# One step of a hybrid HGRN and mLSTM layer with adaptive normalization

A Trainium2 kernel in Tile, and a series of changes to it. Each change is traced through the code, then its result is given.

The kernel normalizes token chunks of 128 rows, transposes and modulates them, and keeps them as high and low F32R parts in `hhi` and `hlo`. Weight units are streamed from DRAM through the `raw` and `w8` rings, split into high and low parts, and multiplied by TensorE in `proj_ct` and `proj_tok`, where for the prompt chunks three products accumulate in one PSUM bank. Recurrences, gates and other side work are Python generators in `rec`, which `pump` advances between projection steps. Their results go through DRAM tiles to an output loop that multiplies by `w_out`, adds the residual, and applies the final norm. Pools hand out slots by tag, and the scheduler places the semaphores from the recorded reads and writes of each tile.

## The inputs

The reference program's inputs, by name, type and shape:

~~~text
x_prompt: float32 [1, 2048, 1024]
x_sample: float32 [8, 4, 1024]
c_prompt: float32 [1, 1024]
c_sample: float32 [8, 1024]
state_hgrn: float32 [1, 8, 8, 128, 128]
state_mlstm_C: float32 [1, 8, 4, 256, 256]
state_mlstm_n: float32 [1, 8, 4, 256]
state_mlstm_m: float32 [1, 8, 4]
state_mlstm_conv: float32 [1, 8, 3, 1024]
w_ada: float32 [1, 1024, 3072]
b_ada: float32 [1, 3072]
norm_g: float32 [1, 1024]
w_in: float32 [1, 1024, 7176]
b_in: float32 [1, 7176]
hgrn_lb_logits: float32 [2, 1024]
hgrn_norm_g: float32 [1, 1024]
mlstm_conv_w: float32 [1, 4, 1024]
mlstm_conv_b: float32 [1, 1024]
mlstm_wq: float32 [1, 256, 4, 4]
mlstm_wk: float32 [1, 256, 4, 4]
mlstm_wv: float32 [1, 256, 4, 4]
mlstm_norm_g: float32 [1, 1024]
mlstm_skip: float32 [1, 1024]
w_out: float32 [1, 2048, 1024]
final_g: float32 [1024]
~~~

## The kernel

This version passes the check below. Parts that the changes do not touch are left out, as marked.

~~~python
from collections import deque
from contextlib import ExitStack
import concourse.bass as bass
import concourse.tile as tile
from concourse import mybir
from concourse._compat import with_exitstack
F32 = mybir.dt.float32
F32R = mybir.dt.float32r
I32 = mybir.dt.int32
BF16 = mybir.dt.bfloat16
AF = mybir.ActivationFunctionType
ALU = mybir.AluOpType
PSUM = bass.MemoryType.PSUM
DRAM = bass.MemoryType.DRAM
P = 128
D = 1024
KD = D // P
NPR = 2048
NSEQ = 8
SLEN = 4
NSM = NSEQ * SLEN
SEG = 512
NSEG = NPR // SEG
CH = 128
HC = CH // 2
NCH = SEG // CH
SAMPLED = (2, 1, 0, 3)
HH = 8
HM = 4
DH = 256
EPS = 1e-6
NEG = -1.0e30
LB_MIN = 0.34
XMIN = -43.0
OQ, OF, OI, OZ, OMU, OMZ, OMO, OMI = (1024 * i for i in range(8))
UNITS = {"v": ("v", OI, 0, True), "f": ("f", OF, 0, False), "F": ("f", OF, 1, False), "q": ("q", OQ, 0, False),
         "Q": ("q", OQ, 1, False), "z": ("z", OZ, 0, False), "Z": ("z", OZ, 1, False), "u": ("mu", OMU, 0, False),
         "U": ("mu", OMU, 1, False), "m": ("mz", OMZ, 0, False), "M": ("mz", OMZ, 1, False), "o": ("mo", OMO, 0, True)}
ORDER = (("vfzqFQZuUmMo", "vfqFQzuUZmMo", "vfqFQzuUmMZo", "vfqFQzZuUmMo"),
# ... lines 40 to 42 left out
ACT_SET = "natural_log_exp_and_others"
def bcast_ap(ap, n):
    return bass.AP(tensor=ap.tensor, offset=ap.offset, ap=[[0, n]] + [list(x) for x in ap.ap])
@with_exitstack
def tile_hymba_step(ctx, tc, *args):
    nc = tc.nc
    fl = ctx.enter_context(tc.tile_pool(name="flag", bufs=1))
    flag = fl.tile([1, 1], I32, name="flag")
# ... lines 51 to 55 left out
def hymba_step(ctx, tc, flag, halved, x_prompt, x_sample, c_prompt, c_sample, state_hgrn, state_C, state_n, state_m,
# ... lines 57 to 66 left out
    outc = ctx.enter_context(tc.tile_pool(name="outc", bufs=1))
    dram = ctx.enter_context(tc.tile_pool(name="dram", bufs=1, space=DRAM))
    con = left.enter_context(tc.tile_pool(name="con", bufs=1))
    wk_p = left.enter_context(tc.tile_pool(name="work", bufs=1))
    ring = ctx.enter_context(tc.tile_pool(name="ring", bufs=1, side="right"))
    hpool = right.enter_context(tc.tile_pool(name="hpool", bufs=1, side="right"))
    psr = ctx.enter_context(tc.tile_pool(name="psr", bufs=8, space=PSUM))
    nc.scalar.preload_act_table_set(ACT_SET)
    def act(out, in_, func, bias=0.0, scale=1.0, accum=None):
        kw = {} if accum is None else {"accum_out": accum}
        nc.scalar.activation(out, in_, func, bias=bias, scale=scale, **kw)
    def sigmoid(out, in_, bias=0.0):
        act(out, in_, AF.Exp, scale=-1.0, bias=bias)
        act(out, out, AF.Ln, bias=1.0)
        act(out, out, AF.Exp, scale=-1.0)
    vec, pool, pe, sync = nc.vector, nc.gpsimd, nc.tensor, nc.sync
    def stack_k(t, src, scale=None):
        hi, lo = t[0:NSM], t[NSM:2 * NSM]
        if scale is None:
# ... lines 86 to 90 left out
        act(t[2 * NSM:4 * NSM], t[0:2 * NSM], AF.Copy)
    def stack_v(t, src):
        act(t[0:NSM], src, AF.Copy)
        act(t[NSM:2 * NSM], src, AF.Copy)
        vec.tensor_tensor(t[2 * NSM:3 * NSM], src, t[0:NSM].bitcast(F32), op=ALU.subtract)
        vec.tensor_tensor(t[3 * NSM:4 * NSM], src, t[0:NSM].bitcast(F32), op=ALU.subtract)
    def pscale(out, in_, sc):
        pool.tensor_scalar(out, in_, sc, 0.0, op0=ALU.mult, op1=ALU.add)
    def ps_tile(nm="r"):
        return psr.tile([P, 512], F32, tag="r", name=nm)
    def M(nm, w=SEG + NSM, p=P):
        return wk_p.tile([p, w], F32, tag="M", name=nm, bufs=11)
    def Bt(nm, shape):
        return wk_p.tile(shape, F32, tag="B", name=nm, bufs=9)
    def S2(nm, shape, bufs=6):
        return wk_p.tile(shape, F32, tag="S", name=nm, bufs=bufs)
    def small(nm, shape, bufs=2, dt=F32):
        return wk_p.tile(shape, dt, tag=nm, name=nm, bufs=bufs)
    jp = wk_p.tile([P, P], I32, tag="S", name="jp", bufs=6)
    pool.iota(jp, pattern=[[1, P]], base=0, channel_multiplier=-1)
    ident = outc.tile([P, P], F32, name="ident")
    vec.tensor_scalar(ident, jp, 0.0, None, op0=ALU.is_equal)
    causal = con.tile([P, P], F32, name="causal")
    vec.tensor_scalar(causal, jp, 0.0, None, op0=ALU.is_ge)
    amask = con.tile([P, P], F32, name="amask")
    vec.tensor_scalar(amask, jp, 0.0, NEG, op0=ALU.is_lt, op1=ALU.mult)
    epsc = outc.tile([P, 1], F32, name="epsc")
    vec.memset(epsc, EPS)
    one0 = con.tile([P, 3], F32, name="one0")
    vec.memset(one0, 0.0)
    vec.memset(one0[:, 0:1], 1.0)
    onesm = con.tile([P, P], F32, name="onesm")
    vec.memset(onesm, 1.0 / P)
    def onehot(n, g, nm):
# ... lines 125 to 127 left out
        hi = con.tile([P, n], F32, name=nm)
# ... lines 129 to 133 left out
    ohx = con.tile([P, NSEQ], F32, name="ohx")
    vec.tensor_reduce(ohx, oh4.rearrange("p (r b) -> p b r", b=NSEQ), axis=mybir.AxisListType.X, op=ALU.add)
    sel = con.tile([P, 3, NSM], F32, name="sel")
    vec.tensor_reduce(sel[:, 2], ident.rearrange("p (g m) -> p m g", m=NSM), axis=mybir.AxisListType.X, op=ALU.add)
    quad = con.tile([P, 2], F32, name="quad")
# ... lines 139 to 144 left out
    causal_s = con.tile([NSM, NSEQ, SLEN], F32, name="causal_s")
    vec.tensor_tensor(causal_s, causal[:NSM, :NSM].rearrange("p (s t) -> p s t", t=SLEN),
                      oh4[:NSM, :NSEQ, None].to_broadcast([NSM, NSEQ, SLEN]), op=ALU.mult)
    amask_s = con.tile([NSM, NSM], F32, name="amask_s")
    vec.tensor_scalar(amask_s, causal_s.rearrange("p s t -> p (s t)"), -1.0, -NEG, op0=ALU.add, op1=ALU.mult)
    def reset_mask(t, step, eng):
        eng.memset(t, 1.0)
        eng.memset(t[:, :SEG].rearrange("p (c t) -> p c t", t=step)[:, :, 0:1], 0.0)
        eng.memset(t[:, SEG:].rearrange("p (c t) -> p c t", t=SLEN)[:, :, 0:1], 0.0)
    hmask = con.tile([P, SEG + NSM], BF16, name="hmask")
    reset_mask(hmask, CH if halved else HC, vec)
# ... lines 156 to 159 left out
    def raw_tile():
        return ring.tile([P, D], F32, tag="raw", name="raw", bufs=2 if halved else 3)
    def load_raw(src, c0):
        t = raw_tile().rearrange("p (k m) -> p k m", k=KD)
        sync.dma_start(t, src[:, c0:c0 + P].rearrange("(k p) m -> p k m", p=P))
        return t
    def split(raw, hi, lo, eng=pool):
        act(hi, raw, AF.Copy)
        eng.tensor_tensor(lo, raw, hi.bitcast(F32), op=ALU.subtract)
    class Unit:
        def __init__(self, c0, wide, src=w_in, kept=None, again=False):
            self.c0, self.wide, self.src, self.kept, self.again = c0, wide, src, kept, again
            self.raw = {}
        def load(self, j):
            if not self.again:
                self.raw[j] = load_raw(self.src, self.c0 + P * j)
        def alloc(self):
            if self.wide:
                self.hi = ring.tile([P, KD, 2 * P], F32R, tag="w8", name="whi", bufs=4)
                self.lo = ring.tile([P, KD, 2 * P], F32R, tag="w8", name="wlo", bufs=4)
                self.parts = [x.rearrange("p k m -> p (k m)") for x in (self.hi, self.lo)]
            else:
                t = ring.tile([P, 2, KD, P], F32R, tag="w8", name="w8", bufs=4)
                self.hi, self.lo = t[:, 0], t[:, 1]
                self.parts = [t.rearrange("p a k m -> p (a k m)")]
        def keep(self):
            if self.kept is not None and not self.again:
                for i, x in enumerate(self.parts):
                    sync.dma_start(self.kept[i], x.bitcast(F32))
        def split(self, j, eng):
            if self.again:
                sync.dma_start(self.parts[j].bitcast(F32), self.kept[j])
                return
            c = slice(P * j, P * j + P)
            split(self.raw.pop(j), self.hi[:, :, c], self.lo[:, :, c], eng if self.src is w_in else vec)
    cols = con.tile([P, P], F32, name="cols")
    acol = S2("acol", [P, P])
    pt = ps_tile()
    pe.transpose(pt[:, P:P + 96], arow[:96, :P], ident[:96, :96])
    vec.tensor_copy(acol[:, :96], pt[:, P:P + 96])
    vec.tensor_scalar(acol[:, KD:2 * KD], acol[:, KD:2 * KD], 1.0, None, op0=ALU.add)
    def C(nm, k):
        return cols[:, col[nm] + k:col[nm] + k + 1]
    def C8(nm):
        return cols[:, col[nm]:col[nm] + 8]
    NB = 1 + NSEQ
    sct = S2("sct", [P, KD, 32])
    pool.memset(sct, 0.0)
    sgc = M("sgc", KD * (1 + NSEQ))
    vec.tensor_scalar(sgc, acol[:, 24:96], XMIN, None, op0=ALU.max)
# ... lines 210 to 213 left out
    ML = 32 + NB + 1
    scs = con.tile([P, KD, ML], F32R, name="scs")
    def gate_prep():
        vec.tensor_copy(scs[:, :, :32], sct)
        vec.tensor_tensor(scs[:, :, 32:], sct[:, :, :NB + 1], scs[:, :, :NB + 1].bitcast(F32), op=ALU.subtract)
    rows = M("rows", P)
    off = 0
    col = {}
    row_loads = []
    def load_rows(src, n, nm):
        nonlocal off
        row_loads.append((rows[off:off + n, :P], src))
        col[nm] = off
        off += n
    load_rows(norm_g[0].rearrange("(k p) -> k p", p=P), 8, "norm_g")
# ... lines 229 to 240 left out
    lbw = con.tile([P, 6, KD], F32, name="lbw")
    lb, oml, noml = (con.tile([P, KD], F32, name=n) for n in ("lb", "oml", "noml"))
    def cols_prep():
        pt = ps_tile()
        pe.transpose(pt[:, :P], rows[:, :P], ident)
        vec.tensor_copy(cols, pt[:, :P])
# ... lines 247 to 261 left out
    def flag_prep():
        pt = ps_tile()
        pe.transpose(pt[:1, :P], lbw[:, 5, 0:1], ident)
        vec.tensor_reduce(lbw[0:1, 5, 1:2], pt[:1, :P], axis=mybir.AxisListType.X, op=ALU.min)
        vec.tensor_scalar(flag, lbw[0:1, 5, 1:2], LB_MIN, None, op0=ALU.is_lt)
        yield
    bdw = con.tile([P, 3, KD, 4], F32, name="bdw")
    def bd_fill(dst, n, k, eng):
        eng.tensor_tensor(dst.rearrange("p (g j) -> p g j", j=4), bdw[:, n, k, None, :].to_broadcast([P, 32, 4]),
                          oh4[:, :, None].to_broadcast([P, 32, 4]), op=ALU.mult)
    bdd = dram.tile([P, KD, 2, P], F32, name="bdd")
    gw = M("gw", KD * 36).rearrange("p (k m) -> p k m", k=KD)
    gst = con.tile([P, KD, 100], F32R, name="gst")
    vec.memset(gw, 0.0)
    gb = con.tile([36, 1], F32, name="gb")
# ... lines 277 to 280 left out
    W_T = SEG + NSM
    hhi = hpool.tile([P, KD, W_T + NSM], F32R, name="hhi")
    hlo = hpool.tile([P, KD, W_T + NSM], F32R, name="hlo")
    msh = con.tile([P, KD, 1 + NSEQ], F32, name="msh")
    msc = con.tile([P, KD, 1 + NSEQ], F32, name="msc")
    grow = dram.tile([1 + NSEQ, D], F32, name="grow")
    def x_tiles(s):
        res = [(x_prompt[0, s * SEG + c * CH:s * SEG + (c + 1) * CH], c * CH, CH) for c in range(NCH)]
        if s == 0:
            res.append((x_sample.rearrange("b t d -> (b t) d"), SEG, NSM))
        return res
    def x_load(s, c):
        src, t0, n = x_tiles(s)[c]
        xt = Bt("xt", [P, D])
        sync.dma_start(xt[:n], src)
        return xt, t0, n
    rstd = [con.tile([P, NCH + 1], F32, name=f"rstd{i}") for i in range(2)]
    def x_square(s, c, xt, n):
        ss = small("xss", [P, 2], 4)
        for g in range(2):
            junk = ps_tile("junk")
            act(junk[:n], xt[:n, 512 * g:512 * g + 512], AF.Square, accum=ss[:n, g:g + 1])
        vec.tensor_tensor(rstd[s % 2][:n, c:c + 1], ss[:n, 0:1], ss[:n, 1:2], op=ALU.add)
    def x_rstd(s, c=None, n=P):
        r = rstd[s % 2][:n, :NCH] if c is None else rstd[s % 2][:n, c:c + 1]
        act(r, r, AF.Ln, scale=1.0 / D, bias=epsc[:r.shape[0]])
        act(r, r, AF.Exp, scale=-0.5)
    def x_stats(s):
# ... lines 309 to 314 left out
        x_rstd(s)
    def x_scale(s, c, xt, n):
        pscale(xt[:n], xt[:n], rstd[s % 2][:n, c:c + 1])
    def x_transpose(xt, n, g):
        ps = ps_tile("pxt")
        for q in range(4):
            k = 4 * g + q
            pe.transpose(ps[:, q * CH:q * CH + n], xt[:n, k * P:k * P + P], ident[:n, :n])
        return ps.rearrange("p (q t) -> p q t", q=4)[:, :, :n]
    def x_modulate(xt, t0, n, pss=None, eng=pool, mid=None):
        sts = []
        for g in range(2):
            ps = pss[g] if pss else x_transpose(xt, n, g)
            st = S2("hst", [P, 4, CH])
            for q in range(4):
                k = 4 * g + q
                if n == CH:
                    if g:
                        act(st[:, q], ps[:, q], AF.Identity, scale=msc[:, k, 0:1], bias=msh[:, k, 0:1])
                    else:
                        vec.tensor_scalar(st[:, q], ps[:, q], msc[:, k, 0:1], msh[:, k, 0:1],
                                          op0=ALU.mult, op1=ALU.add)
                else:
                    v = st[:, q, :n].rearrange("p (b t) -> p b t", t=SLEN)
                    vec.tensor_tensor(v, ps[:, q].rearrange("p (b t) -> p b t", t=SLEN),
                                      msc[:, k, 1:, None].to_broadcast([P, NSEQ, SLEN]), op=ALU.mult)
                    vec.tensor_tensor(v, v, msh[:, k, 1:, None].to_broadcast([P, NSEQ, SLEN]), op=ALU.add)
            sts.append((st[:, :, :n], slice(4 * g, 4 * g + 4)))
        if mid:
            mid()
        t = slice(t0, t0 + n)
        for g, (st, ks) in enumerate(sts):
            if g or eng is None:
                act(hhi[:, ks, t], st, AF.Copy)
            else:
                eng.tensor_copy(hhi[:, ks, t], st)
        for st, ks in sts:
            vec.tensor_tensor(hlo[:, ks, t], st, hhi[:, ks, t].bitcast(F32), op=ALU.subtract)
            if n < CH:
                vec.tensor_tensor(hhi[:, ks, W_T:], st, hhi[:, ks, t].bitcast(F32), op=ALU.subtract)
    def sampled(s, i):
        return i == SAMPLED[s]
    def width(smp):
        return W_T if smp else SEG
    def blocks(smp):
        return [(0, W_T // 2), (W_T // 2, W_T // 2)] if smp else [(0, SEG)]
    def toks(smp):
        return [(c, c * CH, CH) for c in range(NCH)] + ([(NCH, SEG, NSM)] if smp else [])
    def fill(junk, n):
        for _ in range(n):
            pe.matmul(junk[:, :P], ident, ident)
    def ada_load(k):
        t = ring.tile([P, 2 * D], F32, tag="w8", name="wada", bufs=4)
        sync.dma_start(t, w_ada[k * P:k * P + P, :2 * D])
        return t
    def ada_rows(step):
        junk, acc = ps_tile("fill"), ps_tile("pada")
        fill(junk, 10)
        w = {k: ada_load(k) for k in range(4)}
        for k in range(KD):
            step(k)
            t = w.pop(k)
            for q in range(4):
                pe.matmul(acc[32 * q:32 * q + 32], sct[:, k], t[:, 512 * q:512 * q + 512], start=(k == 0),
                          stop=(k == KD - 1), skip_group_check=True)
            fill(junk, 5 if k < KD - 1 else 3)
            if k + 4 < KD:
                w[k + 4] = ada_load(k + 4)
        return acc
    def ada_shift_scale(acc):
        r = Bt("arows", [P, 512])
        vec.tensor_copy(r, acc)
        ps = ps_tile("padt")
        for c in range(4):
            pe.transpose(ps[:, c * P:c * P + P], r[:, c * P:c * P + P], ident)
        v = ps.rearrange("p (c q b) -> p q c b", c=4, q=4)
        for x, dst in ((0, msh), (1, msc)):
            vec.tensor_tensor(dst.rearrange("p (g c) b -> p g c b", g=2), v[:, 2 * x:2 * x + 2, :, :NB],
                              acol[:, x * KD:x * KD + KD].rearrange("p (g c) -> p g c", g=2)[:, :, :, None]
                              .to_broadcast([P, 2, 4, NB]), op=ALU.add)
        vec.tensor_tensor(msc, msc, C8("norm_g")[:, :, None].to_broadcast([P, KD, NB]), op=ALU.mult)
    def ada_gate(g, u):
        Q = 2 * P
        gt = S2("gt", [P, 2, Q])
        c = slice(g * Q, g * Q + Q)
        sync.dma_start(gt[:NB, 0], bcast_ap(b_ada[0, 2 * D + g * Q:2 * D + g * Q + Q], NB))
        ps = ps_tile("pgate")
        for k in range(KD):
            for w in (u.hi, u.lo):
                pe.matmul(ps[:ML, :Q], scs[:, k], w[:, k, :], start=(k == 0 and w is u.hi), stop=(k == KD - 1 and w is u.lo))
        yield
        vec.tensor_tensor(gt[:NB, 1], ps[:NB, :Q], gt[:NB, 0], op=ALU.add)
        vec.tensor_tensor(gt[:NB, 1], gt[:NB, 1], ps[32:32 + NB, :Q], op=ALU.add)
        store(grow[:, c], gt[:NB, 1])
        yield
    if halved:
        same = {n: onehot(P // n, n, f"same{n}") for n in (64, 32, 16, 8, 4, 2)}
        hE, hqE = (con.tile([P, SEG + NSM], F32, name=n) for n in ("hE", "hqE"))
    sdr = dram.tile([HH, P, P], F32, name="sdr")
    cdr = dram.tile([HM, P, 2, DH + 2], F32, name="cdr")
    def state():
        return small("Sc", [P, P], 3)
    def state_load(s, h):
        if not s:
            return None
        t = state()
        sync.dma_start(t, sdr[h])
        return t
    mcar = con.tile([HM, 1], F32, name="mcar")
    vec.memset(mcar, 0.0)
    mutail = con.tile([P, KD, 3], F32, name="mutail")
    vec.memset(mutail, 0.0)
    ctail = con.tile([P, KD, 3 + 3 * NSEQ], F32, name="ctail")
    nst = con.tile([P, NSEQ, HM, 2], F32, name="nst")
    chist = con.tile([P, KD, 3 * NSEQ], F32, name="chist")
    atm = [con.tile([P, NCH, CH], F32, name=f"atm{i}") for i in range(2)]
    for a in atm:
        vec.memset(a, 0.0)
    atms = [con.tile([NSM, NSM], F32, name=f"atms{i}") for i in range(2)]
    for a in atms:
        vec.memset(a, 0.0)
    ydr = [dram.tile([2 * D, SEG], F32, name=f"ydr{s}") for s in range(NSEG)]
    yds = dram.tile([2 * D, NSM], F32, name="yds")
    rdr = [dram.tile([HM, width(s == 0)], F32, name=f"rdr{s}") for s in range(NSEG)]
    zcs = con.tile([NSM, 4, HM], F32, name="zcs")
    zq = con.tile([P, 2, HM], F32, name="zq")
    decs = con.tile([P, HM, NSEQ], F32, name="decs")
    ddr = [dram.tile([HM, NCH + NSEQ], F32, name=f"ddr{s}") for s in range(NSEG)]
    def proj_ct(smp, u, evac):
        for b, (t0, n) in enumerate(blocks(smp)):
            ps = ps_tile("pct")
            i = 0
            for k in range(KD):
                for w, h in ((u.hi, hhi), (u.lo, hhi), (u.hi, hlo)):
                    pe.matmul(ps[:, :n], w[:, k, :], h[:, k, t0:t0 + n], start=(i == 0), stop=(i == 3 * KD - 1))
                    i += 1
                if k == 3 and len(blocks(smp)) == 1:
                    yield
            evac(ps, t0, n)
            yield
    def proj_tok(smp, u, evac):
        for c, t0, n in toks(smp):
            ps = ps_tile("ptok")
            i = 0
            for k in range(KD):
                if n == CH:
                    for w, h in ((u.hi, hhi), (u.lo, hhi), (u.hi, hlo)):
                        pe.matmul(ps[:, :2 * P], h[:, k, t0:t0 + n], w[:, k, :], start=(i == 0), stop=(i == 3 * KD - 1))
                        i += 1
                else:
                    for w in (u.hi, u.lo):
                        pe.matmul(ps[:2 * n, :2 * P], hhi[:, k, SEG:], w[:, k, :], start=(i == 0), stop=(i == 2 * KD - 1))
                        i += 1
            evac(ps, c, n)
            yield
    rec = []
    stores = deque()
    late = deque()
    def pump(n=1):
        for _ in range(n):
            for _ in range(len(stores)):
                d, f = stores.popleft()
                if d:
# ... lines 478 to 480 left out
            for g in list(rec):
                if next(g, "end") == "end":
                    rec.remove(g)
            while late:
                late.popleft()()
    def drain(g=None):
        while rec and (g is None or g in rec):
            pump()
    def store(dst, src):
        stores.append((1, lambda: sync.dma_start(dst, src)))
    def v_masked(v4, vc):
        vx = wk_p.tile([P, NSEQ, P], F32R, tag="B", name="vexp", bufs=9)
        pool.tensor_tensor(vx, v4[:, None, vc].bitcast(F32).to_broadcast([P, NSEQ, P]),
                           ohx[:, :, None].to_broadcast([P, NSEQ, P]), op=ALU.mult)
        return vx
    def hgrn(s, h, d):
        smp = sampled(s, h // 2)
        W = width(smp)
# ... lines 499 to 501 left out
        S = state_load(s, h)
        tn, hq, (v, v4), vc = d["tn"], d["hq"], d["v"], d["vc"]
        G = M("G")
# ... lines 505 to 508 left out
        def decays():
            vec.tensor_tensor_scan(G[:, :W], hmask[:, :W], G[:, :W], 0.0, op0=ALU.mult, op1=ALU.add)
            vec.tensor_copy(mid, g4[:, :, 0, CH // 2 - 1:CH // 2])
            vec.tensor_tensor(g4[:, :, 0], g4[:, :, 0], mid.to_broadcast([P, NCH, CH // 2]), op=ALU.subtract)
            pool.tensor_scalar(tn[:, :W], tn[:, :W], noml[:, h:h + 1], oml[:, h:h + 1], op0=ALU.mult, op1=ALU.add)
# ... lines 514 to 525 left out
        def scaled():
            vec.tensor_tensor(beta[:, :NCH - 1], sm[:, 0:NCH - 1], sm[:, NCH + 1:2 * NCH], op=ALU.mult)
            vec.tensor_tensor(Ep[:, :W], hq[:, :W], Ep[:, :W], op=ALU.mult)
            vec.tensor_tensor(tn[:, :W], tn[:, :W], G[:, :W], op=ALU.mult)
# ... lines 530 to 563 left out
        R = [None] * NCH
# ... lines 565 to 615 left out
    def halves(t, w):
        x = t.rearrange("p (b t) -> p b t", t=w)
        return x, x[:, :, w // 2 - 1:w // 2].to_broadcast(list(x.shape))
    def hgrn_halved(s, h, d):
        smp = sampled(s, h // 2)
        W = width(smp)
# ... lines 622 to 624 left out
        S = state_load(s, h)
        tn, hq, (v, v4), vc = d["tn"], d["hq"], d["v"], d["vc"]
        G = M("G")
# ... lines 628 to 633 left out
        for w in (128, 64, 32, 16, 8, 4, 2, 1):
            e = W if w <= SLEN else SEG
            if w > 1:
                x, ref = halves(G[:, :e], w)
                E = hE[:, :e].rearrange("p (b t) -> p b t", t=w)
# ... lines 639 to 707 left out
        R = [None] * NCH
# ... lines 709 to 739 left out
    def hgrn_out(s, h, po, ops):
        smp = ops is not None
        W = width(smp)
# ... lines 743 to 766 left out
        if smp:
# ... lines 768 to 770 left out
            act(sq, sq, AF.Exp, scale=-0.5)
        def finish():
            vec.tensor_tensor(sz[:, :W], sz[:, :W], y[:, :W], op=ALU.mult)
            vec.scalar_tensor_tensor(y[:, :SEG], pn, C("hg", h), sz[:, :SEG], op0=ALU.mult, op1=ALU.mult)
            if smp:
                vec.scalar_tensor_tensor(ops, ops, C("hg", h), sq, op0=ALU.mult, op1=ALU.mult)
                vec.tensor_tensor(y[:, SEG:W], ops, sz[:, SEG:W], op=ALU.mult)
            y_store(s, h, y, W)
# ... lines 779 to 781 left out
    def y_store(s, k, y, W):
        r = slice(k * P, k * P + P)
        store(ydr[s][r, :], y[:, :SEG])
        if W > SEG:
            store(yds[r, :], y[:, SEG:W])
    def gates(s):
        smp = s == 0
        W = width(smp)
# ... lines 790 to 839 left out
        Z = M("gZ")
# ... lines 841 to 897 left out
    def conv(s, i, j, d):
        smp = sampled(s, i)
        W = width(smp)
# ... lines 901 to 928 left out
    def mlstm_prep(s, i, d):
        smp = sampled(s, i)
        W = width(smp)
# ... lines 932 to 944 left out
        vx = d["vx"] = [wk_p.tile([P, NCH, DH + 2], F32R, tag="B", name=f"vx{a}", bufs=9) for a in range(2)]
# ... lines 946 to 980 left out
    def mlstm(s, i, d):
        last, smp = s == NSEG - 1, sampled(s, i)
        W = width(smp)
# ... lines 984 to 1018 left out
        def mm3(out, a, b, c):
            for q, (x, y) in enumerate(((0, 0), (1, 0), (0, 1))):
                pe.matmul(out[:, :DH + 2], a[:, x], b[y][:, c], start=(q == 0), stop=(q == 2))
# ... lines 1022 to 1087 left out
        def cs_store(b):
            cs = cst.pop(b)
            sync.dma_start(C_s[0, b, i].rearrange("(j p) v -> p j v", p=P), cs[:, :, :DH])
        def kx_make(b):
            kx = small("kx", [P, DH], 2, F32R)
            vec.tensor_scalar(kx, ks.bitcast(F32), ohx[:, b:b + 1], None, op0=ALU.mult)
            return kx
# ... lines 1095 to 1166 left out
    def mlstm_out(s, i, d, num, nums):
        last, smp = s == NSEG - 1, sampled(s, i)
        W = width(smp)
        zc, _ = gd[s]
        xc, szm, (tho, ths) = d["xc"], d["szm"], d["tho"]
        sets = [(num, P, NCH, tho, zc[:, :NCH, 3, i])]
        if smp:
            sets.append((nums, NSM, 1, ths[:NSM, None, :], zcs[:, 3, i:i + 1]))
        for nm, n, nch, og, floor in sets:
            f = small("fin", [P, 4, NCH], 3)
            den, rh, ss, kap = (f[:n, a, :nch] for a in range(4))
            dcol = nm[:n, :, DH]
            vec.scalar_tensor_tensor(den, dcol, -1.0, dcol, op0=ALU.mult, op1=ALU.max)
            vec.tensor_tensor(den, den, floor, op=ALU.max)
            vec.reciprocal(rh, den)
            g = nm[:n, :, :DH]
            vec.tensor_tensor(g, og, g, op=ALU.mult)
            junk = small("st", [P, DH], 2)
            for c in range(nch):
                act(junk[:n], nm[:n, c, :DH], AF.Square, scale=f[:n, 1, c:c + 1], accum=f[:n, 2, c:c + 1])
            act(ss, ss, AF.Ln, scale=1.0 / DH, bias=epsc[:n])
            act(ss, ss, AF.Exp, scale=-0.5)
            def scale(nm=nm, n=n, nch=nch, f=f):
                vec.tensor_tensor(f[:n, 3, :nch], f[:n, 2, :nch], f[:n, 1, :nch], op=ALU.mult)
                for c in range(nch):
                    pscale(nm[:n, c, :DH], nm[:n, c, :DH], f[:n, 3, c:c + 1])
            late.append(scale)
        yield
        yield
        yield
        for j in range(2):
            k = 2 * i + j
            parts = []
            ph = ps_tile("ph")
            for c in range(NCH):
                pe.transpose(ph[:, c * CH:c * CH + CH], num[:, c, j * P:j * P + P], ident)
            parts.append((ph, 0, SEG))
            if smp:
                ph = ps_tile("ph")
                pe.transpose(ph[:, :NSM], nums[:, 0, j * P:j * P + P], ident[:NSM, :NSM])
                parts.append((ph, SEG, NSM))
            xs = M("xs")
            e = M("e")
            sigmoid(e[:, :W], szm[:, j, :W])
            pscale(xs[:, :W], xc[:, j, :W], C("sk", k))
            def finish(j=j, k=k, parts=parts, xs=xs, e=e):
                for p_, t0, n in parts:
                    vec.scalar_tensor_tensor(xs[:, t0:t0 + n], p_[:, :n], C("mg", k), xs[:, t0:t0 + n],
                                             op0=ALU.mult, op1=ALU.add)
                vec.tensor_tensor(szm[:, j, :W], szm[:, j, :W], e[:, :W], op=ALU.mult)
                vec.tensor_tensor(xs[:, :W], xs[:, :W], szm[:, j, :W], op=ALU.mult)
                y_store(s, KD + k, xs, W)
            late.append(finish)
            yield
            yield
    def group_units(i, order):
        for a in order:
            kind, o, j, wide = UNITS[a]
            n = i if wide else 2 * i + j
            yield kind, n, o + (2 * n if wide else n) * P, wide
    kept = {}
    def keep_for(c0, wide):
        if c0 not in kept:
            kept[c0] = [dram.tile([P, 2 * D], F32, name=f"wdr{c0}_{i}") for i in range(2 if wide else 1)]
        return kept[c0]
# ... lines 1232 to 1251 left out
    KO = 2 * D // P
    KA, NH = 4, 3
    class OutUnit:
        wide = False
        def __init__(self, k):
            self.k = k
        def load(self, j):
            self.raw = raw_tile()
            sync.dma_start(self.raw, w_out[self.k * P:self.k * P + P, :])
        def alloc(self):
            t = ring.tile([P, 2, D], F32R, tag="w8", name="wo8", bufs=4)
            self.hi, self.lo = t[:, 0], t[:, 1]
        def split(self, j, eng):
            split(self.raw, self.hi, self.lo, eng)
    units += [(NSEG, "out", k, OutUnit(k)) for k in range(KA)]
# ... lines 1267 to 1271 left out
    def cost(u):
        return 2 if units[u][3].wide else 1
    def stream(u, n=1, eng=pool):
        while n and npiece[0] < len(pieces):
            v, j = pieces[npiece[0]]
            if sum(cost(x) for x in range(u, v + 1)) > 4:
                break
            load_pieces(npiece[0])
            unit = units[v][3]
            if j == 0:
                unit.alloc()
            unit.split(j, eng)
            npiece[0] += 1
            n -= 1
        load_pieces(npiece[0] + 1)
    def load_pieces(p):
        while nload[0] <= min(p, len(pieces) - 1):
            v, j = pieces[nload[0]]
            units[v][3].load(j)
            nload[0] += 1
    def stream_unit(u, eng=pool):
        while npiece[0] < len(pieces) and pieces[npiece[0]][0] <= u:
            stream(u, eng=eng)
    hd = {}
    md = {}
    def ct_evac(t, fn, bias, scale):
        def evac(ps, t0, w):
            act(t[:, t0:t0 + w], ps[:, :w], fn, bias=bias, scale=scale)
        return evac
    def ct_bias(t, bias):
        def evac(ps, t0, w):
            vec.tensor_scalar(t[:, t0:t0 + w], ps[:, :w], bias, XMIN, op0=ALU.add, op1=ALU.max)
        return evac
    def run_unit(u, steps=1, after=None):
# ... lines 1306 to 1329 left out
            def evac(ps, t0, w):
                e = min(t0 + w, SEG)
                act(t[:, j, 3 + t0:3 + e], ps[:, :e - t0], AF.Identity, bias=C("bmu", n))
                if t0 + w > SEG:
                    act(t[:, j, 3 + SEG:].rearrange("p (q t) -> p q t", t=3 + SLEN)[:, :, 3:],
                        ps[:, e - t0:w].rearrange("p (q t) -> p q t", t=SLEN), AF.Identity, bias=C("bmu", n))
# ... lines 1336 to 1338 left out
        else:
            t = Bt(kind, [P, NCH, 2 * P])
            ts = small(kind + "s", [P, 2 * P], 1) if smp else None
            bb = bias.pop(u)
            def evac(ps, c, w):
                if c < NCH:
                    vec.tensor_tensor(t[:, c], ps[:, :2 * P], bb, op=ALU.add)
                else:
                    vec.tensor_tensor(ts[:NSM], ps[:NSM, :2 * P], bb[:NSM], op=ALU.add)
                    vec.tensor_tensor(ts[:NSM], ts[:NSM], ps[NSM:2 * NSM, :2 * P], op=ALU.add)
            g = proj_tok(smp, unit, evac)
        stream_unit(u)
        unit.keep()
        for k_, _ in enumerate(g):
            stream(u)
            if after is not None:
                after(k_)
            pump(steps)
        if kind in ("v", "mo"):
            bias_load(u + 1)
        if kind == "q":
            d = hd[n]
            d["vc"] = slice((n % 2) * P, (n % 2) * P + P)
            d["v"] = hd["v", n // 2]
            rec.append((hgrn_halved if halved else hgrn)(s, n, d))
        elif kind == "v":
            hd["v", n] = t, None
            if ts is not None:
                v4 = small("v4", [P, 2 * P], 1, F32R)
                stack_v(v4, ts[:NSM])
                hd["v", n] = t, v4
        elif kind == "z":
            hd["z", n] = t
        elif kind == "mu" and n % 2 == 0:
            rec.append(conv(s, n // 2, 0, md[s, n // 2]))
        elif kind == "mu" and n % 2 == 1:
            i = n // 2
            if mrec[0] is not None:
                drain(mrec[0])
            mrec[0] = mlstm(s, i, md[s, i])
            rec.append(mrec[0])
        elif kind == "mz" and n % 2 == 1:
            md[s, n // 2]["szm_ready"] = True
        elif kind == "mo":
            rec.append(mo_sigmoid(s, n, t, ts))
    def mo_sigmoid(s, n, t, ts):
        for m in [t[:, 0:2], t[:, 2:4]] + ([ts[:NSM]] if ts is not None else []):
            vec.tensor_scalar(m, m, XMIN, None, op0=ALU.max)
            sigmoid(m, m)
            yield
        md.setdefault((s, n), {})["tho"] = (t, ts)
    mrec = [None]
    def bd_prep():
        act(gst[:, :, :36], gw, AF.Copy)
        act(gst[:, :, 36:64], gw[:, :, 4:32], AF.Copy)
        vec.tensor_tensor(gst[:, :, 64:], gw, gst[:, :, :36].bitcast(F32), op=ALU.subtract)
        vec.tensor_scalar(bdw[:, 1], bdw[:, 1], DH ** -0.5, None, op0=ALU.mult)
        bt = {}
        for k in range(KD + 2):
            if k >= 2:
                ps = ps_tile("pb")
                pe.matmul(ps[:, :P], bt[k - 2][:, 2], bt[k - 2][:, 3])
                if k % 4 == 2:
                    bo = Bt("bo", [P, 4, 2, P])
                bd_fill(bo[:, (k - 2) % 4, 0], 2, k - 2, pool)
                vec.tensor_copy(bo[:, (k - 2) % 4, 1], ps[:, :P])
                if k % 4 == 1:
# ... lines 1406 to 1412 left out
            if k < KD:
                t = bt[k] = S2("bt", [P, 4, P])
                bd_fill(t[:, 0], 0, k, pool)
                bd_fill(t[:, 1], 1, k, pool)
            yield
            yield
            yield
    x0 = []
    def x_norm(c):
        x_square(0, c, x0[c][0], x0[c][2])
        x_rstd(0, c)
        x_scale(0, c, x0[c][0], x0[c][2])
    pre = []
    def ada_step(k):
        if k < 4:
            for d in row_loads[4 * k:4 * k + 4]:
                sync.dma_start(*d)
        if k == 0:
            x0.append(x_load(0, 1))
        if k in (2, 4):
            x_norm(k // 2 - 1)
        if k == 3:
            gate_prep()
        if k == 4:
            pre.extend(x_transpose(x0[0][0], CH, g) for g in range(2))
        if k == 5:
            cols_prep()
    x0.append(x_load(0, 0))
    acc = ada_rows(ada_step)
    assert len(row_loads) <= 16
    load_pieces(1)
    for c in range(2, NCH):
        x0.append(x_load(0, c))
    ada_shift_scale(acc)
    class Lazy:
        def tensor_tensor(self, *a, **k):
            late.append(lambda: vec.tensor_tensor(*a, **k))
    def flush():
        while late:
            late.popleft()()
    stream(0)
    stream(0, eng=Lazy())
    fill(ps_tile("fill"), 10)
    x_modulate(*x0[0], pss=pre, eng=None, mid=flush)
    x_norm(2)
    x_modulate(*x0[1], eng=None)
    x_norm(3)
    def after_first(k_):
        if k_ < 2:
            x_modulate(*x0[k_ + 2], eng=None)
    def sample_prep():
        xt, t0, n = x_load(0, NCH)
        ct = Bt("ct", [P, D])
        sync.dma_start(ct[:3 * NSEQ], state_conv[0].rearrange("b r d -> (b r) d"))
# ... lines 1467 to 1469 left out
        yield
        x_square(0, NCH, xt, n)
        yield
        x_rstd(0, NCH, NSM)
        x_scale(0, NCH, xt, n)
        yield
        yield
        yield
        x_modulate(xt, t0, n)
        yield
        ps = ps_tile("pch")
# ... lines 1481 to 1509 left out
    def y_head_load(i):
        s, t0, n = tiles[i]
        yh[i] = M("yr", KA * CH).rearrange("p (k t) -> p k t", k=KA)
        sync.dma_start(yh[i], ydr[s][:KA * P, t0:t0 + n].rearrange("(k p) t -> p k t", p=P))
    def y_head_split(i):
        r = yh[i]
        y = yh[i] = wk_p.tile([P, KA, 2 * CH], F32R, tag="B", name="yh", bufs=9)
        act(y[:, :, :CH], r, AF.Copy)
        vec.tensor_tensor(y[:, :, CH:], r, y[:, :, :CH].bitcast(F32), op=ALU.subtract)
# ... lines 1519 to 1523 left out
        def x_next(c):
            nxt[c] = x_load(s + 1, c)
        def x_now(c):
            x_scale(s + 1, c, nxt[c][0], nxt[c][2])
# ... lines 1528 to 1566 left out
    opa = ctx.enter_context(tc.tile_pool(name="opa", bufs=1, side="right"))
# ... lines 1568 to 1577 left out
    def y_split(i):
        n = tiles[i][2]
        y = opa.tile([P, KO, 2 * CH], F32R, tag="y", name="y", bufs=2)
# ... lines 1581 to 1584 left out
    def x_out(i):
        s, t0, n = tiles[i]
        xt = op.tile([P, D], F32, tag="xo", name="xo", bufs=2)
        if n == CH:
            sync.dma_start(xt, x_prompt[0, s * SEG + t0:s * SEG + t0 + CH])
        else:
            sync.dma_start(xt[:n], x_sample.rearrange("b t d -> (b t) d"))
        return xt
    def out_mm(i, k, acc, gs=(0, 1)):
        n = tiles[i][2]
        wh, wl = wo[k]
        y = (yh if i < NH and k < KA else yt)[i]
        hi, lo, both = y[:, k, :n], y[:, k, n:2 * n], y[:, k, :2 * n]
        mm = ((hi, wh), (lo, wh), (hi, wl)) if n == CH else ((both, wh), (both, wl))
        for g in gs:
            for q, (a, b) in enumerate(mm):
                pe.matmul(acc[g][:n if n == CH else 2 * n], a, b[:, 512 * g:512 * g + 512],
                          start=(k == 0 and q == 0), stop=(k == KO - 1 and q == len(mm) - 1))
    def out_acc():
        return [ps_tile("pout"), ps_tile("pout")]
    y_load(0)
    accs = {}
    for i in range(NH):
        accs[i] = out_acc()
        for k in range(KA):
            out_mm(i, k, accs[i])
            pump()
        if i == 0:
# ... lines 1613 to 1615 left out
    def wo_load(k):
        r = raw_tile()
        sync.dma_start(r, w_out[k * P:k * P + P, :])
        return r
    raws = {k: wo_load(k) for k in range(KA, KA + 2)}
    drain()
    while stores:
        stores.popleft()[1]()
    left.close()
    op = ctx.enter_context(tc.tile_pool(name="op", bufs=1))
    op.tile([P, 8], F32, name="oppad")
    for k in range(KA, KO):
        if k + 2 < KO:
            raws[k + 2] = wo_load(k + 2)
        h = op.tile([P, D], F32R, name=f"wh{k}")
        l = op.tile([P, D], F32R, name=f"wl{k}")
        r = raws.pop(k)
        act(h, r, AF.Copy)
        (pool if k % 3 == 2 else vec).tensor_tensor(l, r, h.bitcast(F32), op=ALU.subtract)
        wo.append((h, l))
        out_mm(0, k, accs[0])
        if k < 2 * KA:
            out_mm(1, k, accs[1])
        elif k >= 3 * KA:
            out_mm(1, k - KA, accs[1])
        if k == KO - 2:
            y_load(2)
    fg = op.tile([P, D], F32, name="fg")
    sync.dma_start(fg, bcast_ap(final_g, P))
    gt = op.tile([P, D], F32, name="gate")
    sync.dma_start(gt, bcast_ap(grow[0], P))
    for k in range(KO - KA, KO):
        out_mm(1, k, accs[1])
    y_split(2)
    done = None
    for i, (s, t0, n) in enumerate(tiles):
        if n == CH:
            dst = y_prompt[0, s * SEG + t0:s * SEG + t0 + CH]
        else:
            dst = y_sample.rearrange("b t d -> (b t) d")
            for b in range(NSEQ):
                sync.dma_start(gt[b * SLEN:(b + 1) * SLEN], bcast_ap(grow[1 + b], SLEN))
        if 2 <= i < len(tiles) - 1:
            y_load(i + 1)
            y_split(i + 1)
        xt = x_out(i)
        if done is not None:
            sync.dma_start(*done)
        if i < 2:
            acc = accs[i]
        else:
            acc = accs[i] if i < NH else out_acc()
            if i < len(tiles) - 1:
                for k in range(KA if i < NH else 0, KO):
                    out_mm(i, k, acc)
            else:
                for g in range(2):
                    for k in range(KO):
                        out_mm(i, k, acc, (g,))
        o = op.tile([P, D], F32, tag="oo", name="oo", bufs=2)
        ss = op.tile([P, 4], F32, tag="oss", name="oss", bufs=2)
        for g in range(2):
            nn = slice(512 * g, 512 * g + 512)
            if n == CH:
                vec.tensor_tensor(o[:n, nn], acc[g][:n], gt[:n, nn], op=ALU.mult)
            else:
                act(o[:n, nn], acc[g][:n], AF.Copy)
                vec.tensor_tensor(o[:n, nn], o[:n, nn], acc[g][n:2 * n], op=ALU.add)
                vec.tensor_tensor(o[:n, nn], o[:n, nn], gt[:n, nn], op=ALU.mult)
            vec.tensor_tensor(o[:n, nn], o[:n, nn], xt[:n, nn], op=ALU.add)
            act(xt[:n, nn], o[:n, nn], AF.Square, accum=ss[:n, 2 + g:3 + g])
        vec.tensor_tensor(ss[:n, 0:1], ss[:n, 2:3], ss[:n, 3:4], op=ALU.add)
        act(ss[:n, 1:2], ss[:n, 0:1], AF.Ln, scale=1.0 / D, bias=epsc[:n])
        act(ss[:n, 1:2], ss[:n, 1:2], AF.Exp, scale=-0.5)
        vec.scalar_tensor_tensor(o[:n], o[:n], ss[:n, 1:2], fg[:n], op0=ALU.mult, op1=ALU.mult)
        done = dst, o[:n]
    sync.dma_start(*done)
_INS = ['x_prompt', 'x_sample', 'c_prompt', 'c_sample', 'state_hgrn', 'state_mlstm_C', 'state_mlstm_n',
        'state_mlstm_m', 'state_mlstm_conv', 'w_ada', 'b_ada', 'norm_g', 'w_in', 'b_in', 'hgrn_lb_logits',
        'hgrn_norm_g', 'mlstm_conv_w', 'mlstm_conv_b', 'mlstm_wq', 'mlstm_wk', 'mlstm_wv', 'mlstm_norm_g',
        'mlstm_skip', 'w_out', 'final_g']
_OUTS = [((1, 2048, 1024), 'float32'), ((8, 4, 1024), 'float32'), ((1, 1, 8, 128, 128), 'float32'),
         ((1, 1, 4, 256, 256), 'float32'), ((1, 1, 4, 256), 'float32'), ((1, 1, 4), 'float32'),
         ((1, 1, 3, 1024), 'float32'), ((1, 8, 8, 128, 128), 'float32'), ((1, 8, 4, 256, 256), 'float32'),
         ((1, 8, 4, 256), 'float32'), ((1, 8, 4), 'float32'), ((1, 8, 3, 1024), 'float32')]
def kernel(**inputs):
    import numpy as _np
    import concourse.bacc as _bacc
    import concourse.tile as _tile
    from concourse import mybir as _mybir
    from concourse.bass_utils import run_bass_kernel_spmd as _run
    nc = _bacc.Bacc("TRN2", target_bir_lowering=False, num_devices=1)
    arrays, args = {}, []
    for name in _INS:
        a = _np.ascontiguousarray(inputs[name])
        arrays[f"in_{name}_dram"] = a
        args.append(nc.dram_tensor(f"in_{name}_dram", a.shape, _mybir.dt.from_np(a.dtype), kind="ExternalInput").ap())
    for i, (shape, dtype) in enumerate(_OUTS):
        dt = _mybir.dt.from_np(_np.dtype(dtype))
        args.append(nc.dram_tensor(f"out_{i}_dram", shape, dt, kind="ExternalOutput").ap())
    with _tile.TileContext(nc) as tc:
        tile_hymba_step(tc, *args)
    r = _run(nc, [arrays], core_ids=[0])
    return tuple(r.results[0][f"out_{i}_dram"] for i in range(len(_OUTS)))
~~~

## The check

Each version is built for the chip and then run in the instruction-level simulator with its race detector on. The run must end, and the outputs must be finite and agree with the reference within bounds. A version can fail by a data race (a PSUM bank conflict among them), a semaphore race, a deadlock, NaN or inf, wrong values, a read of memory that it has not written, or a refusal by the build. The simulator fills memory that was never written with NaN and refuses most reads of bytes that still belong to an earlier tile. Tile gives a tile its slot at its first write; tiles of one tag take their slots in the order in which the code first writes them, while other ready work may be reordered; a deadlock over slots is found when the kernel is built.

## Change 1, to the kernel above

This one passes the check and is taken as given; some later changes start from it.

~~~diff
--- before.py
+++ after.py
@@ -175,13 +175,14 @@
                 self.raw[j] = load_raw(self.src, self.c0 + P * j)
         def alloc(self):
             if self.wide:
-                self.hi = ring.tile([P, KD, 2 * P], F32R, tag="w8", name="whi", bufs=4)
-                self.lo = ring.tile([P, KD, 2 * P], F32R, tag="w8", name="wlo", bufs=4)
-                self.parts = [x.rearrange("p k m -> p (k m)") for x in (self.hi, self.lo)]
+                self.half = [ring.tile([P, KD // 2, 2, 2 * P], F32R, tag="w8", name="wh8", bufs=4) for _ in range(2)]
+                self.parts = [x.rearrange("p k a m -> p (k a m)") for x in self.half]
             else:
                 t = ring.tile([P, 2, KD, P], F32R, tag="w8", name="w8", bufs=4)
                 self.hi, self.lo = t[:, 0], t[:, 1]
                 self.parts = [t.rearrange("p a k m -> p (a k m)")]
+        def both(self, k):
+            return self.half[k // 4][:, k % 4]
         def keep(self):
             if self.kept is not None and not self.again:
                 for i, x in enumerate(self.parts):
@@ -191,7 +192,12 @@
                 sync.dma_start(self.parts[j].bitcast(F32), self.kept[j])
                 return
             c = slice(P * j, P * j + P)
-            split(self.raw.pop(j), self.hi[:, :, c], self.lo[:, :, c], eng if self.src is w_in else vec)
+            raw, e = self.raw.pop(j), eng if self.src is w_in else vec
+            if self.wide:
+                for a, t in enumerate(self.half):
+                    split(raw[:, 4 * a:4 * a + 4], t[:, :, 0, c], t[:, :, 1, c], e)
+            else:
+                split(raw, self.hi, self.lo, e)
     cols = con.tile([P, P], F32, name="cols")
     acol = S2("acol", [P, P])
     pt = ps_tile()
@@ -400,8 +406,8 @@
         sync.dma_start(gt[:NB, 0], bcast_ap(b_ada[0, 2 * D + g * Q:2 * D + g * Q + Q], NB))
         ps = ps_tile("pgate")
         for k in range(KD):
-            for w in (u.hi, u.lo):
-                pe.matmul(ps[:ML, :Q], scs[:, k], w[:, k, :], start=(k == 0 and w is u.hi), stop=(k == KD - 1 and w is u.lo))
+            for y in range(2):
+                pe.matmul(ps[:ML, :Q], scs[:, k], u.both(k)[:, y], start=(k == 0 and y == 0), stop=(k == KD - 1 and y == 1))
         yield
         vec.tensor_tensor(gt[:NB, 1], ps[:NB, :Q], gt[:NB, 0], op=ALU.add)
         vec.tensor_tensor(gt[:NB, 1], gt[:NB, 1], ps[32:32 + NB, :Q], op=ALU.add)
@@ -455,16 +461,17 @@
     def proj_tok(smp, u, evac):
         for c, t0, n in toks(smp):
             ps = ps_tile("ptok")
-            i = 0
             for k in range(KD):
+                w = u.both(k)
                 if n == CH:
-                    for w, h in ((u.hi, hhi), (u.lo, hhi), (u.hi, hlo)):
-                        pe.matmul(ps[:, :2 * P], h[:, k, t0:t0 + n], w[:, k, :], start=(i == 0), stop=(i == 3 * KD - 1))
-                        i += 1
+                    mm = [(hhi, w.rearrange("p a m -> p (a m)")), (hlo, w[:, 0])]
+                    for i, (h, x) in enumerate(mm if k < KD - 1 else mm[::-1]):
+                        pe.matmul(ps[:, :x.shape[-1]], h[:, k, t0:t0 + n], x, start=(k == 0 and i == 0),
+                                  stop=(k == KD - 1 and i == 1), skip_group_check=True)
                 else:
-                    for w in (u.hi, u.lo):
-                        pe.matmul(ps[:2 * n, :2 * P], hhi[:, k, SEG:], w[:, k, :], start=(i == 0), stop=(i == 2 * KD - 1))
-                        i += 1
+                    for y in range(2):
+                        pe.matmul(ps[:2 * n, :2 * P], hhi[:, k, SEG:], w[:, y], start=(k == 0 and y == 0),
+                                  stop=(k == KD - 1 and y == 1))
             evac(ps, c, n)
             yield
     rec = []
@@ -1189,7 +1196,10 @@
             def scale(nm=nm, n=n, nch=nch, f=f):
                 vec.tensor_tensor(f[:n, 3, :nch], f[:n, 2, :nch], f[:n, 1, :nch], op=ALU.mult)
                 for c in range(nch):
-                    pscale(nm[:n, c, :DH], nm[:n, c, :DH], f[:n, 3, c:c + 1])
+                    if c % 2:
+                        pscale(nm[:n, c, :DH], nm[:n, c, :DH], f[:n, 3, c:c + 1])
+                    else:
+                        vec.tensor_scalar(nm[:n, c, :DH], nm[:n, c, :DH], f[:n, 3, c:c + 1], None, op0=ALU.mult)
             late.append(scale)
         yield
         yield
@@ -1343,6 +1353,7 @@
             def evac(ps, c, w):
                 if c < NCH:
                     vec.tensor_tensor(t[:, c], ps[:, :2 * P], bb, op=ALU.add)
+                    vec.tensor_tensor(t[:, c], t[:, c], ps[:, 2 * P:], op=ALU.add)
                 else:
                     vec.tensor_tensor(ts[:NSM], ps[:NSM, :2 * P], bb[:NSM], op=ALU.add)
                     vec.tensor_tensor(ts[:NSM], ts[:NSM], ps[NSM:2 * NSM, :2 * P], op=ALU.add)
@@ -1395,6 +1406,8 @@
         vec.tensor_scalar(bdw[:, 1], bdw[:, 1], DH ** -0.5, None, op0=ALU.mult)
         bt = {}
         for k in range(KD + 2):
+            while k == 6 and 0 not in gd:
+                yield
             if k >= 2:
                 ps = ps_tile("pb")
                 pe.matmul(ps[:, :P], bt[k - 2][:, 2], bt[k - 2][:, 3])
@@ -1427,21 +1440,19 @@
         if k < 4:
             for d in row_loads[4 * k:4 * k + 4]:
                 sync.dma_start(*d)
-        if k == 0:
-            x0.append(x_load(0, 1))
-        if k in (2, 4):
-            x_norm(k // 2 - 1)
+        if k == 2:
+            x_norm(0)
         if k == 3:
             gate_prep()
         if k == 4:
             pre.extend(x_transpose(x0[0][0], CH, g) for g in range(2))
-        if k == 5:
+        if k == KD - 1:
             cols_prep()
     x0.append(x_load(0, 0))
     acc = ada_rows(ada_step)
     assert len(row_loads) <= 16
     load_pieces(1)
-    for c in range(2, NCH):
+    for c in range(1, NCH):
         x0.append(x_load(0, c))
     ada_shift_scale(acc)
     class Lazy:
@@ -1450,12 +1461,12 @@
     def flush():
         while late:
             late.popleft()()
-    stream(0)
-    stream(0, eng=Lazy())
+    stream(0, 2, eng=Lazy())
     fill(ps_tile("fill"), 10)
     x_modulate(*x0[0], pss=pre, eng=None, mid=flush)
+    x_norm(1)
+    x_modulate(*x0[1], eng=None)
     x_norm(2)
-    x_modulate(*x0[1], eng=None)
     x_norm(3)
     def after_first(k_):
         if k_ < 2:
@@ -1631,7 +1642,7 @@
         l = op.tile([P, D], F32R, name=f"wl{k}")
         r = raws.pop(k)
         act(h, r, AF.Copy)
-        (pool if k % 3 == 2 else vec).tensor_tensor(l, r, h.bitcast(F32), op=ALU.subtract)
+        vec.tensor_tensor(l, r, h.bitcast(F32), op=ALU.subtract)
         wo.append((h, l))
         out_mm(0, k, accs[0])
         if k < 2 * KA:
~~~

## Change 2, on top of change 1

This one passes the check and is taken as given; some later changes start from it.

~~~diff
--- before.py
+++ after.py
@@ -1196,10 +1196,7 @@
             def scale(nm=nm, n=n, nch=nch, f=f):
                 vec.tensor_tensor(f[:n, 3, :nch], f[:n, 2, :nch], f[:n, 1, :nch], op=ALU.mult)
                 for c in range(nch):
-                    if c % 2:
-                        pscale(nm[:n, c, :DH], nm[:n, c, :DH], f[:n, 3, c:c + 1])
-                    else:
-                        vec.tensor_scalar(nm[:n, c, :DH], nm[:n, c, :DH], f[:n, 3, c:c + 1], None, op0=ALU.mult)
+                    pscale(nm[:n, c, :DH], nm[:n, c, :DH], f[:n, 3, c:c + 1])
             late.append(scale)
         yield
         yield
@@ -1353,7 +1350,6 @@
             def evac(ps, c, w):
                 if c < NCH:
                     vec.tensor_tensor(t[:, c], ps[:, :2 * P], bb, op=ALU.add)
-                    vec.tensor_tensor(t[:, c], t[:, c], ps[:, 2 * P:], op=ALU.add)
                 else:
                     vec.tensor_tensor(ts[:NSM], ps[:NSM, :2 * P], bb[:NSM], op=ALU.add)
                     vec.tensor_tensor(ts[:NSM], ts[:NSM], ps[NSM:2 * NSM, :2 * P], op=ALU.add)
~~~

## Change 3, on top of change 2

~~~diff
--- before.py
+++ after.py
@@ -1350,6 +1350,7 @@
             def evac(ps, c, w):
                 if c < NCH:
                     vec.tensor_tensor(t[:, c], ps[:, :2 * P], bb, op=ALU.add)
+                    vec.tensor_tensor(t[:, c], t[:, c], ps[:, 2 * P:], op=ALU.add)
                 else:
                     vec.tensor_tensor(ts[:NSM], ps[:NSM, :2 * P], bb[:NSM], op=ALU.add)
                     vec.tensor_tensor(ts[:NSM], ts[:NSM], ps[NSM:2 * NSM, :2 * P], op=ALU.add)
@@ -1402,8 +1403,6 @@
         vec.tensor_scalar(bdw[:, 1], bdw[:, 1], DH ** -0.5, None, op0=ALU.mult)
         bt = {}
         for k in range(KD + 2):
-            while k == 6 and 0 not in gd:
-                yield
             if k >= 2:
                 ps = ps_tile("pb")
                 pe.matmul(ps[:, :P], bt[k - 2][:, 2], bt[k - 2][:, 3])
@@ -1638,7 +1637,7 @@
         l = op.tile([P, D], F32R, name=f"wl{k}")
         r = raws.pop(k)
         act(h, r, AF.Copy)
-        vec.tensor_tensor(l, r, h.bitcast(F32), op=ALU.subtract)
+        (pool if k % 3 == 2 else vec).tensor_tensor(l, r, h.bitcast(F32), op=ALU.subtract)
         wo.append((h, l))
         out_mm(0, k, accs[0])
         if k < 2 * KA:
~~~

The change restores the addition of `ps[:, 2 * P:]` in `evac`, removes the wait on `gd` from `bd_prep`, and gives every third `l` subtraction in the output loop to GpSimd. Two things are to be checked: whether `bd_prep` can take its `bt` and second `bo` slots without blocking tiles that `gates` needs, and whether the two adds in `evac` together cover all products in `ps`.

`bd_prep` first writes a `bt` tile of tag `S`, 6 slots, in each round with `k < KD`, and a `bo` tile of tag `B`, 9 slots, at `k == 2` and `k == 6`. The product of `bt[k - 2]` is coded ahead of the first write of `bt[k]`, so at most three `S` slots are its own, and the three `yield`s that end a round carry no condition. With the pause gone, the loop reads as the kernel above prints it. `proj_tok` yields once per chunk in both, and the prologue writes four `xt` and then `arows` in both, so `S` and `B` slots are asked for in one sequence and `gates` meets no new holder.

In `proj_tok` the `hhi` product at `k == 0` starts all 512 columns. High times `hhi` and high times `hlo` land in columns 0 to 255, low times `hhi` in 256 to 511. `evac` adds the first range with `bb`, then the second, so each product counts once.

For `k` of 5, 8, 11 and 14 GpSimd touches only SBUF tiles.

Verdict: it passes the check.

Result: the version passed the check.

## Change 4, on top of change 2

~~~diff
--- before.py
+++ after.py
@@ -1402,8 +1402,6 @@
         vec.tensor_scalar(bdw[:, 1], bdw[:, 1], DH ** -0.5, None, op0=ALU.mult)
         bt = {}
         for k in range(KD + 2):
-            while k == 6 and 0 not in gd:
-                yield
             if k >= 2:
                 ps = ps_tile("pb")
                 pe.matmul(ps[:, :P], bt[k - 2][:, 2], bt[k - 2][:, 3])
@@ -1638,7 +1636,7 @@
         l = op.tile([P, D], F32R, name=f"wl{k}")
         r = raws.pop(k)
         act(h, r, AF.Copy)
-        vec.tensor_tensor(l, r, h.bitcast(F32), op=ALU.subtract)
+        (pool if k % 3 == 2 else vec).tensor_tensor(l, r, h.bitcast(F32), op=ALU.subtract)
         wo.append((h, l))
         out_mm(0, k, accs[0])
         if k < 2 * KA:
~~~

The change removes from `bd_prep` the wait for key 0 in `gd` and gives every third `l` subtraction in the output loop to GpSimd. Two things are to be checked: whether the order in which `bd_prep` first writes tiles of tags `S` and `B` always lets a slot come free, and whether each `l` is complete before `out_mm` reads it.

In round `k` the product of `bt[k - 2]` is coded before `bd_fill(t[:, 0], 0, k, pool)` first writes `bt[k]`, so the loop spans at most three of six `S` slots. `bo` takes one of nine `B` slots at `k == 2` and again at `k == 6`. The three printed `yield`s of a round carry no condition, so no printed line makes what `bd_prep` holds wait for key 0. Without the `while` the loop is the one that the kernel above prints, and `run_unit` calls `pump(steps)` once per step of `proj_tok` in both. The prologue first writes four `xt` and then `arows` in both. First writes of `bd_prep` and `gates` therefore interleave as in that listing, and a slot comes free for each.

GpSimd writes `l` for `k` of 5, 8, 11 and 14. Its inputs `r` and `h` and its output lie in SBUF, and `wl{k}` has a slot of its own. The subtraction is coded after `act(h, r, AF.Copy)` and before `out_mm(0, k, accs[0])`. The scheduler makes GpSimd wait for `h` and TensorE wait for `l`, so each `l` is complete when it is read.

Verdict: it passes the check.

Result: the version passed the check.

## Change 5, on top of change 1

~~~diff
--- before.py
+++ after.py
@@ -1672,35 +1672,44 @@
         xt = x_out(i)
         if done is not None:
             sync.dma_start(*done)
-        if i < 2:
-            acc = accs[i]
-        else:
+        o = op.tile([P, D], F32, tag="oo", name="oo", bufs=2)
+        ss = op.tile([P, 6], F32, tag="oss", name="oss", bufs=2)
+        def finish(ps, g, w, col):
+            nn = slice(w * g, w * g + w)
+            if n == CH:
+                vec.tensor_tensor(o[:n, nn], ps[:n, :w], gt[:n, nn], op=ALU.mult)
+            else:
+                act(o[:n, nn], ps[:n, :w], AF.Copy)
+                vec.tensor_tensor(o[:n, nn], o[:n, nn], ps[n:2 * n, :w], op=ALU.add)
+                vec.tensor_tensor(o[:n, nn], o[:n, nn], gt[:n, nn], op=ALU.mult)
+            vec.tensor_tensor(o[:n, nn], o[:n, nn], xt[:n, nn], op=ALU.add)
+            act(ps[:n, :w], o[:n, nn], AF.Square, accum=ss[:n, col:col + 1])
+            vec.tensor_tensor(xt[:n, nn], o[:n, nn], fg[:n, nn], op=ALU.mult)
+        if n == CH:
             acc = accs[i] if i < NH else out_acc()
-            if i < len(tiles) - 1:
+            if i >= 2:
                 for k in range(KA if i < NH else 0, KO):
                     out_mm(i, k, acc)
-            else:
-                for g in range(2):
-                    for k in range(KO):
-                        out_mm(i, k, acc, (g,))
-        o = op.tile([P, D], F32, tag="oo", name="oo", bufs=2)
-        ss = op.tile([P, 4], F32, tag="oss", name="oss", bufs=2)
-        for g in range(2):
-            nn = slice(512 * g, 512 * g + 512)
-            if n == CH:
-                vec.tensor_tensor(o[:n, nn], acc[g][:n], gt[:n, nn], op=ALU.mult)
-            else:
-                act(o[:n, nn], acc[g][:n], AF.Copy)
-                vec.tensor_tensor(o[:n, nn], o[:n, nn], acc[g][n:2 * n], op=ALU.add)
-                vec.tensor_tensor(o[:n, nn], o[:n, nn], gt[:n, nn], op=ALU.mult)
-            vec.tensor_tensor(o[:n, nn], o[:n, nn], xt[:n, nn], op=ALU.add)
-            act(xt[:n, nn], o[:n, nn], AF.Square, accum=ss[:n, 2 + g:3 + g])
-        vec.tensor_tensor(ss[:n, 0:1], ss[:n, 2:3], ss[:n, 3:4], op=ALU.add)
+            parts = 2
+            for g in range(2):
+                finish(acc[g], g, 512, 2 + g)
+        else:
+            parts = 4
+            for g in range(4):
+                ps = ps_tile("pout")
+                for k in range(KO):
+                    for q, w in enumerate(wo[k]):
+                        pe.matmul(ps[:2 * n, :2 * P], yt[i][:, k, :2 * n], w[:, 2 * P * g:2 * P * g + 2 * P],
+                                  start=(k == 0 and q == 0), stop=(k == KO - 1 and q == 1))
+                finish(ps, g, 2 * P, 2 + g)
+        vec.tensor_reduce(ss[:n, 0:1], ss[:n, 2:2 + parts], axis=mybir.AxisListType.X, op=ALU.add)
         act(ss[:n, 1:2], ss[:n, 0:1], AF.Ln, scale=1.0 / D, bias=epsc[:n])
         act(ss[:n, 1:2], ss[:n, 1:2], AF.Exp, scale=-0.5)
-        vec.scalar_tensor_tensor(o[:n], o[:n], ss[:n, 1:2], fg[:n], op0=ALU.mult, op1=ALU.mult)
+        vec.tensor_scalar(o[:n, :512], xt[:n, :512], ss[:n, 1:2], None, op0=ALU.mult)
+        act(o[:n, 512:], xt[:n, 512:], AF.Copy, scale=ss[:n, 1:2])
         done = dst, o[:n]
-    sync.dma_start(*done)
+    for g in range(2):
+        sync.dma_start(done[0][:, 512 * g:512 * g + 512], done[1][:, 512 * g:512 * g + 512])
 _INS = ['x_prompt', 'x_sample', 'c_prompt', 'c_sample', 'state_hgrn', 'state_mlstm_C', 'state_mlstm_n',
         'state_mlstm_m', 'state_mlstm_conv', 'w_ada', 'b_ada', 'norm_g', 'w_in', 'b_in', 'hgrn_lb_logits',
         'hgrn_norm_g', 'mlstm_conv_w', 'mlstm_conv_b', 'mlstm_wq', 'mlstm_wk', 'mlstm_wv', 'mlstm_norm_g',
~~~

The change moves the output tail into `finish`, computes the sample tile in four column blocks, writes squares into PSUM, multiplies by `fg` before the row scale, and splits the last store. Two things are to be checked: whether `finish` has read all it needs from `ps` before the squares overwrite it, and whether `tensor_reduce` sums exactly the `ss` columns written for that tile.

`finish` reads `ps` once for a prompt tile, in the multiply by `gt`. For the 32 sample rows it reads twice: a copy of rows 0 to 31 and an add of rows 32 to 63. Every read ends in `o`, and `act(ps[:n, :w], o[:n, nn], AF.Square, accum=ss[:n, col:col + 1])` takes `o` as input after those writes. The squares thus land after the last read of `ps`. They are fp32, which the Trainium skill's page "PSUM — Partial Sum Buffer" allows ScalarE to write. `xt` is likewise added into `o` before it receives `o` times `fg`.

A prompt tile fills columns 2 and 3 of `ss`, and `parts = 2` reduces `2:4`. The sample tile fills columns 2 to 5, and `parts = 4` reduces `2:6` of six columns. Both sums cover 1024 squares, as 2 times 512 or 4 times 256.

Each sample `ps` takes 16 times 2 matmuls, with `start` only on the first. The row scale covers columns 0 to 511 on VectorE and 512 to 1023 on ScalarE, and the two closing stores cover the same halves.

Verdict: it passes the check.

Result: the version passed the check.

## Change 6, on top of change 1

~~~diff
--- before.py
+++ after.py
@@ -1440,13 +1440,15 @@
         if k < 4:
             for d in row_loads[4 * k:4 * k + 4]:
                 sync.dma_start(*d)
-        if k == 2:
-            x_norm(0)
+        if k == 0:
+            x0.append(x_load(0, 1))
+        if k in (2, 4):
+            x_norm(k // 2 - 1)
         if k == 3:
             gate_prep()
         if k == 4:
             pre.extend(x_transpose(x0[0][0], CH, g) for g in range(2))
-        if k == KD - 1:
+        if k == 5:
             cols_prep()
     x0.append(x_load(0, 0))
     acc = ada_rows(ada_step)
~~~

The change makes `ada_step` load chunk 1 at `k == 0`, normalize chunks 0 and 1 at steps 2 and 4, and call `cols_prep` at step 5. Two things are to be checked: whether all of `rows` is loaded before `cols_prep` transposes it, and whether `x0[c]` holds chunk `c` for every `c`, so that `x_modulate` writes every prompt column of `hhi` and `hlo`.

Steps 0 to 3 issue `row_loads[4 * k:4 * k + 4]`, at most 16 loads in all, and `assert len(row_loads) <= 16` bounds the list. `cols_prep` at step 5 is coded after every one of them, and the scheduler makes its transpose wait for those writes to `rows`. That place holds.

`x0` receives chunk 0 before `ada_rows` and chunk 1 at `k == 0`. The loop `for c in range(1, NCH)` is unchanged, so it appends chunks 1, 2 and 3 at indices 2, 3 and 4. The prologue modulates `x0[0]` and `x0[1]`, and `after_first` modulates `x0[2]` and `x0[3]`. Their `t0` values are 0, 128, 128 and 256. Chunk 3, with `t0` 384, sits at index 4, past all four, so columns 384 to 511 of `hhi` stay unwritten.

`proj_tok` at `c == 3` multiplies `hhi` there before `hlo`, and reads unwritten bytes. A second fault, `x_norm(1)` run twice on `x0[1]`, only alters values, in columns that `x0[2]` rewrites.

Verdict: it reads memory that it has not written, or goes out of bounds.

Result: the version read memory that it had not written, or went out of bounds.

~~~text
RuntimeError: Attempt to read data for sbuf tensor hhi_158 (id: 38) accessed memory that's uninitialized
~~~
